# A change to a kernel

A Trainium2 kernel in raw Bass. Each change is traced through the code before it is run; then its result is given, and at the end why.

## The inputs

From the reference program:

~~~python
D_MODEL = 1024
BATCH = 1
SEQ = 2048
DEPTH = 1
GRID_W = 64
FNET_GROUPS = 4
FNET_GROUP_DIM = 128
FNET_WIDTH = FNET_GROUPS * FNET_GROUP_DIM
NA_HEADS = 8
NA_HEAD_DIM = 64
NA_WIDTH = NA_HEADS * NA_HEAD_DIM
NA_ROW_WIN = 8
NA_COL_WIN = 16
RPB_ROWS = 2 * NA_ROW_WIN - 1
RPB_COLS = 2 * NA_COL_WIN - 1
N_BRANCHES = 2
IN_WIDTH = FNET_WIDTH + 3 * NA_WIDTH + N_BRANCHES * D_MODEL
D_FF = 2816
CONV_W = 3
RMS_EPS = 1e-6
kernel_name = "fnet_natten_gated_hybrid_encoder"
_drawn_inputs = setup_inputs
def setup_inputs(seed: int = 0) -> dict:
    key = jax.random.key(seed)
    ks = jax.random.split(key, 16)
    f32 = jnp.float32
    L, D = DEPTH, D_MODEL
    nrm = lambda k, shape, scale: jax.random.normal(k, shape, f32) * scale
    return {
        "x": jax.random.normal(ks[0], (BATCH, SEQ, D), f32),
        "norm1_g": 1.0 + nrm(ks[1], (L, D), 0.05),
        "w_in": nrm(ks[2], (L, D, IN_WIDTH), D ** -0.5),
        "b_gate": nrm(ks[3], (L, N_BRANCHES, D), 0.1),
        "rpb": nrm(ks[4], (L, NA_HEADS, RPB_ROWS, RPB_COLS), 0.5),
        "w_fa": nrm(ks[5], (L, FNET_WIDTH, D), FNET_WIDTH ** -0.5),
        "w_nb": nrm(ks[6], (L, NA_WIDTH, D), NA_WIDTH ** -0.5),
        "w_out": nrm(ks[7], (L, D, D), D ** -0.5),
        "norm2_g": 1.0 + nrm(ks[8], (L, D), 0.05),
        "w_up": nrm(ks[9], (L, D, 2 * D_FF), D ** -0.5),
        "conv_w": nrm(ks[10], (L, CONV_W, 2 * D_FF), CONV_W ** -0.5),
        "conv_b": nrm(ks[11], (L, 2 * D_FF), 0.02),
        "w_down": nrm(ks[12], (L, D_FF, D), D_FF ** -0.5),
        "final_g": 1.0 + nrm(ks[13], (D,), 0.05),
    }
def setup_inputs(seed=0):
    import zlib
    import numpy as np
    out = dict(_drawn_inputs(seed))
    spreads = {}
    factors = {'b_gate': 3.641, 'conv_b': 4.155}
    for name, (base, spread) in spreads.items():
        noise = np.random.default_rng([zlib.crc32(name.encode()), seed]).standard_normal(out[name].shape)
        drawn = base * np.exp(spread * noise) if base else spread * noise
        out[name] = __import__('jax').numpy.asarray(drawn.astype(out[name].dtype))
    for name, factor in factors.items():
        out[name] = (out[name] * factor).astype(out[name].dtype)
    return out
~~~

## The kernel

This version passes the check below. Parts that the changes do not touch are left out, as marked.

~~~python
from contextlib import ExitStack
import numpy as np
import concourse.bass as bass
from concourse import mybir
F32 = mybir.dt.float32
F32R = mybir.dt.float32r
BF16 = mybir.dt.bfloat16
ALU = mybir.AluOpType
ACT = mybir.ActivationFunctionType
AX = mybir.AxisListType
P = 128
D = 1024
SEQ = 2048
KD = D // P
NTOK = SEQ // P
BLK = 512
NBLK = SEQ // BLK
TPB = BLK // P
GRID_W = 64
FNET_GROUPS, FNET_DIM = 4, 128
FNET_W = FNET_GROUPS * FNET_DIM
HEADS, HEAD_DIM = 8, 64
NA_W = HEADS * HEAD_DIM
ROW_WIN, COL_WIN = 8, 16
D_FF = 2816
EPS = 1e-6
BANKS = 8
QR, QC = 8, 16
def f32(ap):
    return ap.bitcast(F32)
SPLIT = ((0, 0), (0, 1), (1, 0))
def at_least(engine, sem, value):
    if value > 0:
        engine.wait_ge(sem, value)
class Pool:
    def __init__(self, nc, ctx, tag):
        self.nc, self.ctx, self.tag = nc, ctx, tag
    def sb(self, name, shape, dt=F32):
        return self.ctx.enter_context(self.nc.sbuf_tensor(f"{self.tag}_{name}", shape, dt))
    def banks(self):
        return self.ctx.enter_context(self.nc.psum_tensor(f"{self.tag}_psum", [P, BANKS, BLK], F32))
    def sem(self, name):
        return self.ctx.enter_context(self.nc.semaphore(f"{self.tag}_{name}"))
    def sems(self, name, n):
        return [self.sem(f"{name}{i}") for i in range(n)]
KEPT = 4
LOW = 2 * KD * BLK + 2 * KEPT * KD * P
def kept_tokens(low):
    return low[:, 0:2 * KD * BLK].rearrange("p (a k t) -> p a k t", a=2, k=KD)
def kept_weights(low):
    return low[:, 2 * KD * BLK:LOW].rearrange("p (a s k q) -> p a s k q", a=2, s=KEPT, k=KD)
def raw_queries(raw):
    return (raw[:, i * SEQ:(i + 1) * SEQ].rearrange("p (r c) -> p r c", c=GRID_W) for i in range(2))
ROWS = SEQ // GRID_W
KR, KC = 16, 32
TI, TJ = ROWS // QR, GRID_W // QC
ROW0 = [min(max(QR * i - ROW_WIN // 2, 0), ROWS - KR) for i in range(TI)]
COL0 = [min(max(QC * j - COL_WIN // 2, 0), GRID_W - KC) for j in range(TJ)]
KIND = [0, 1, 1, 2]
KINDS = 3
NEAR_R, REL_R, REL_C = 31, 46, 64
PAD_R, PAD_C = 8, 16
# ... lines 63 to 69 stand in the diff
ROW_PIECES = (
    ((0, 3, 0, KR, BASE_R[0] - (QR - 1)), (3, QR, ROW_WIN, KR, BASE_R[0] - (QR - 1)), (3, QR, 0, ROW_WIN, NEAR_R)),
    ((0, QR, 0, KR, BASE_R[1] - (QR - 1)),),
    ((3, QR, 0, KR, BASE_R[2] - (QR - 1)), (0, 3, 0, ROW_WIN, BASE_R[2] - (QR - 1)), (0, 3, ROW_WIN, KR, NEAR_R - ROW_WIN)),
)
NEG = -1.0e30
def input_phase(nc, const_in, step, steps, low, raw, x, w_in, norm_g, b_gate, eye, rpb, mask, u_out, qT_out, v_out, kT_out, gT_out, gate_w,
                padded, shifted):
    RAW, STAGES, XS = 2, 4, 2
    with ExitStack() as ctx:
        m = Pool(nc, ctx, "in")
        hA = m.sb("hA", [P, 2, KD, SEQ - BLK], F32R)
        w = m.sb("w", [P, 2, 2, KD, P], F32R)
        hB, keep = kept_tokens(low), kept_weights(low)
        wraw = raw[:, 0:RAW * D].rearrange("p (i k q) -> p i k q", i=RAW, k=KD)
        stage = raw[:, RAW * D:RAW * D + STAGES * BLK].rearrange("p (i t) -> p i t", i=STAGES)
        xt = m.sb("xt", [P, XS, D])
        square = m.sb("square", [P, D], BF16)
        ident = m.sb("ident", [P, P])
        gain = m.sb("gain", [P, D])
        gbias = m.sb("gbias", [P, 2 * KD])
        sumsq = m.sb("sumsq", [P, NTOK])
        mean = m.sb("mean", [P, NTOK])
        root = m.sb("root", [P, NTOK])
        rstd = m.sb("rstd", [P, NTOK])
        corr = m.sb("corr", [P, NTOK])
        scale = m.sb("scale", [P, NTOK])
        ps = m.banks()
        x_in = m.sems("x_in", XS)
        sumsq_done = m.sem("sumsq_done")
        mean_done = m.sem("mean_done")
        root_done = m.sem("root_done")
        x_scaled = m.sem("x_scaled")
        x_turned = m.sem("x_turned")
        head_done = m.sem("head_done")
        tail_done = m.sem("tail_done")
        w_in_raw = m.sems("w_in_raw", RAW)
        w_head = m.sem("w_head")
        w_tail = m.sem("w_tail")
        mm_done = m.sem("mm_done")
        evac_done = m.sem("evac_done")
        stored = m.sems("stored", STAGES)
        gate_stored = m.sem("gate_stored")
        padded_in = m.sem("padded_in")
        UQVK = 16
        NG = 16
        src_tile = [0, 1, 2, 3, 4, 5, 6, 7, 12, 13, 14, 15, 8, 9, 10, 11]
        slot = [0, 1, 2, 3, 4, 5, 4, 5, 0, 1, 2, 3, 4, 5, 4, 5]
        GB = NBLK - 1
        NS = NG - KEPT
        slot += [4 + t % 2 for t in range(NS)] + [t for t in range(KEPT)]
        free_at = [0, 0, 0, 0, 0, 0, 20, 24, 16, 16, 16, 16, 28, 32, 52, 56, 60, 64]
        GATES = 16 + 16 + 16 + 16
        free_at += [GATES + GB * (t - 1) for t in range(2, NS)] + [48] * KEPT
        def half(part, t):
            return w[:, part, slot[t] - KEPT] if slot[t] >= KEPT else keep[:, part, slot[t]]
        def hT(part, k, t0, width):
            if t0 >= SEQ - BLK:
                return hB[:, part, k, t0 - (SEQ - BLK):t0 - (SEQ - BLK) + width]
            return hA[:, part, k, t0:t0 + width]
        def rows(part, ks, t):
            if t * P >= SEQ - BLK:
                return hB[:, part, ks, t * P - (SEQ - BLK):(t + 1) * P - (SEQ - BLK)]
            return hA[:, part, ks, t * P:(t + 1) * P]
        def bank(n):
            return 4 + n % 4 if n < NTOK else n % BANKS
        block = ctx.enter_context(nc.Block())
        @block.sync
        def _(sp):
            def load_w(t):
                if t >= RAW:
                    sp.wait_ge(w_tail, t - RAW + 1)
                sp.dma_start(wraw[:, t % RAW], w_in[src_tile[t]]).then_inc(w_in_raw[t % RAW], 16)
            def store(n, dst):
                sp.wait_ge(evac_done, n + 1)
                sp.dma_start(dst, stage[:, n % STAGES]).then_inc(stored[n % STAGES], 16)
            def store_u(n):
                sp.wait_ge(evac_done, n + 1)
                sp.dma_start(u_out[:, :, n].rearrange("h b c -> b h c"),
                             stage[:, n % STAGES].rearrange("p (h c) -> p h c", h=FNET_GROUPS)
# ... lines 150 to 198 left out
            def insert(full_c, full_r):
                c, nc_ = (0, RPB_C) if full_c else (COL_WIN - 1 - COL_WIN // 2, COL_WIN)
# ... lines 201 to 295 left out
        def _(act):
# ... lines 297 to 328 left out
            for _ in range(16):
                act.wait_ge(mm_done, n + 1)
                act.wait_ge(stored[n % STAGES], 16 * (n // STAGES))
                nc.scalar.activation(stage[:, n % STAGES].rearrange("p (j b c) -> p j b c", b=QR, c=QC),
                                     ps[:, n % BANKS].rearrange("p (b j c) -> p j b c", b=QR, c=QC)[:, :, ::-1],
# ... lines 334 to 399 left out
def fourier_phase(nc, step, steps, low, raw, qk_in, qT, kT, u, pos_table, chan_table, fnT_out, gate_w, b_gate, gT_out):
# ... lines 401 to 407 left out
    c1, c2, c3 = (float(np.cos(np.pi * i / 8)) for i in (1, 2, 3))
# ... lines 409 to 413 left out
    with ExitStack() as ctx:
# ... lines 415 to 500 left out
        def _(dve):
# ... lines 502 to 512 left out
            def dft16(h):
# ... lines 514 to 541 left out
                mac(tmp[:, 2], mn[:, 2], c3 / c1, mn[:, 0])
                mac(tmp[:, 3], mn[:, 2], -c1 / c3, mn[:, 0])
                mac(tmp[:, 4], mn[:, 4], c2, t[:, 4])
                mac(tmp[:, 5], mn[:, 4], c2, t[:, 4], ALU.subtract)
                mac(tmp[:, 6], mn[:, 5], -c3 / c1, mn[:, 3])
                n = mac(tmp[:, 7], mn[:, 3], c3 / c1, mn[:, 5])
                after(n)
                mac(y[:, 1], tmp[:, 2], c1, tmp[:, 0])
                mac(y[:, 7], tmp[:, 2], -c1, tmp[:, 0])
                mac(y[:, 3], tmp[:, 3], c3, tmp[:, 1])
                mac(y[:, 5], tmp[:, 3], -c3, tmp[:, 1])
                mac(y[:, 9], tmp[:, 7], c1, tmp[:, 4])
                mac(y[:, 15], tmp[:, 7], c1, tmp[:, 4], ALU.subtract)
                mac(y[:, 11], tmp[:, 6], c1, tmp[:, 5])
                n = mac(y[:, 13], tmp[:, 6], c1, tmp[:, 5], ALU.subtract)
# ... lines 557 to 667 left out
                    last.then_inc(gate_mm, 1)
            def positions(g):
                pe.wait_ge(tab_tail, 2)
                pe.wait_ge(y_tail, 2 * g + 2)
                for j in range(XB):
                    n = USES * g + j
                    claim(n)
                    for d in range(2 * j, min(2 * j + 2, ND)):
                        parts = [d] if d in (0, 8) else [d, 8 + d]
                        mms = [(i, a, b) for i in parts for a, b in SPLIT]
                        for q, (i, a, b) in enumerate(mms):
                            last = nc.tensor.matmul(ps[:, n % FB, (d % 2) * 256:(d % 2) * 256 + 256],
                                                    Y[:, a, i, 0:P], tab[:, b, i],
                                                    start=(q == 0), stop=(q == len(mms) - 1))
                    last.then_inc(x_mm, 1)
            def channels(g):
                pe.wait_ge(x_tail, XB * (g + 1))
                for q, (d, w) in enumerate(DS):
                    for r in range(2):
                        n = USES * g + XB + 2 * q + r
                        claim(n)
                        for i, (a, b) in enumerate(SPLIT):
                            last = nc.tensor.matmul(ps[:, n % FB, 0:w * P], ctab[:, a, r], X[:, b, d:d + w, r],
                                                    start=(i == 0), stop=(i == 2))
                    last.then_inc(out_mm, 1)
            gates(0, 1, 2, 3, 4)
            positions(0)
            gates(5, 6)
            channels(0)
            positions(1)
            gates(7, 8, 9)
            channels(1)
            gates(10)
            positions(2)
            gates(11, 12)
            channels(2)
            gates(13)
            positions(3)
            gates(14)
            channels(3)
            gates(15)
def fourier_tables():
    A, N = SEQ // P, SEQ
    b, c = np.arange(P)[:, None], np.arange(P)[None, :]
    pos = np.zeros((P, A, 2 * P), np.float64)
    for d in range(A // 2 + 1):
        th = 2 * np.pi * ((b * (A * c + d)) % N) / N
        pos[:, d] = np.concatenate([np.cos(th), -np.sin(th)], 1)
        if 0 < d < 8:
            sign = 1.0 if d == 6 else -1.0
            pos[:, 8 + d] = sign * np.concatenate([np.sin(th), np.cos(th)], 1)
    th = 2 * np.pi * ((b * c) % FNET_DIM) / FNET_DIM
    chan = np.stack([np.cos(th), np.sin(th)], 1)
    return pos.astype(np.float32), chan.astype(np.float32)
def window_mask():
    return np.full((P, 2 * HEADS * REL_R * REL_C // P), NEG, np.float32)
def attention_phase(nc, const_in, low, raw, qk_in, qT, kT, v, shifted, eye, atT_out):
    KT = KR * KC // P
    VG = ROWS // 4
    TILES = TI * TJ
    N = HEADS * TILES
    NB = KINDS * KINDS
    PARTS = 4
    SB, PTB, OB, TB = (0, 1, 2), (3, 4), (5, 6), 7
    with ExitStack() as ctx:
        m = Pool(nc, ctx, "at")
        qraw, kraw = raw_queries(raw)
        size = 2 * SEQ
        qs, kh, kl = (low[:, i * size:(i + 1) * size].rearrange("p (h r c) -> p h r c", h=2, c=GRID_W)
                      for i in range(3))
        vs = m.sb("vs", [P, 2, VG * TJ, HEAD_DIM])
        bias = m.sb("bias", [P, 2, NB, KR * KC])
        neg = m.sb("neg", [P, 3, KR * KC])
        prob = m.sb("prob", [P, 3, KR * KC])
        pT = m.sb("pT", [P, 3, KT, P])
        o = m.sb("o", [P, 2, TILES, 2 * HEAD_DIM])
        atT = m.sb("atT", [P, ROWS, GRID_W])
        ident = m.sb("ident", [P, P])
        negmax = m.sb("negmax", [P, N])
        total = m.sb("total", [P, N])
# ... lines 748 to 753 stand in the diff
        turned, evac, stored = m.sem("turned"), m.sem("evac"), m.sem("stored")
        def whole(h):
            return h + 2
        def where(n):
            h, t = divmod(n, TILES)
            return h, t, t // TJ, t % TJ
        def turn_at(n):
            pair, t = divmod(n, 2 * TILES)
            if pair and t in (3, 5, 7, 9):
                return pair - 1, (t - 3) // 2
            return None
        block = ctx.enter_context(nc.Block())
        @block.sync
        def _(sp):
            sp.dma_start(ident[:, :], eye).then_inc(const_in, 16)
            def load_bias(h, i):
                for j in range(KINDS):
                    rows = shifted[j, h]
                    for r0, r1, k0, k1, base in ROW_PIECES[i]:
                        src = bass.AP(rows.tensor, rows.offset + (base + r0 + k0) * KC,
                                      [[KC, r1 - r0], [REL_R * KC, QC], [1, (k1 - k0) * KC]])
                        sp.dma_start(bias[r0 * QC:r1 * QC, h % 2, i * KINDS + j, k0 * KC:k1 * KC], src
                                     ).then_inc(bias_in[h % 2][i], 16)
            def load_values(h):
                run = VG * HEAD_DIM
                for j in range(TJ):
                    rows = v[h]
                    src = bass.AP(rows.tensor, rows.offset + COL0[j] * run, [[GRID_W * run, 4], [run, KC], [1, run]])
                    sp.dma_start(vs[:, h % 2, j * VG:(j + 1) * VG].rearrange("p g d -> p (g d)"), src
                                 ).then_inc(v_in[h % 2], 16)
            def load(h):
                if h:
                    sp.wait_ge(q_tail, whole(h - 1))
                    sp.wait_ge(k_tail, whole(h - 1))
                    for half in range(2):
                        for dst, src in ((qraw, qT), (kraw, kT)):
                            sp.dma_start(dst[half * HEAD_DIM:(half + 1) * HEAD_DIM].rearrange("p r c -> p (r c)"),
                                         src[h * HEAD_DIM:(h + 1) * HEAD_DIM, :]).then_inc(qk_in, 16)
                if h >= 2:
                    sp.wait_ge(s_red, TILES * (h - 1))
                if h == 0:
                    load_bias(0, 0)
                    load_values(0)
                    load_bias(0, 1)
                    load_bias(0, 2)
                    return
                for i in range(KINDS):
                    load_bias(h, i)
                if h >= 2:
                    sp.wait_ge(o_mm, TILES * (h - 1))
                load_values(h)
            def store(pair):
                sp.wait_ge(evac, 4 * (pair + 1))
                sp.dma_start(atT_out[pair * P:(pair + 1) * P, :], atT[:, :]).then_inc(stored, 16)
            for h in range(HEADS):
                load(h)
                if h >= 4 and h % 2 == 0:
                    store((h - 4) // 2)
            for pair in range((HEADS - 3) // 2, HEADS // 2):
                store(pair)
            sp.wait_ge(stored, 16 * (HEADS // 2))
        @block.gpsimd
        def _(pool):
            G = nc.gpsimd
            up = slice(HEAD_DIM, P)
            for rows, heads in ((slice(0, QR), 3), (slice(QR, ROWS), 2 * PARTS)):
                pool.wait_ge(qk_heads, heads)
                if heads > 3:
                    pool.wait_ge(q_tail, 1)
                G.tensor_tensor(qs[up, 0, rows], qraw[up, rows], f32(qs[up, 0, rows]), ALU.subtract).then_inc(q_tail, 1)
            pool.wait_ge(q_tail, whole(0))
            for h in range(1, HEADS):
                s = h % 2
                pool.wait_ge(qk_heads, 2 * PARTS * h + PARTS)
                if h > 1:
                    pool.wait_ge(k_tail, whole(h - 1))
                G.tensor_tensor(qs[up, s], qraw[up], f32(qs[up, s]), ALU.subtract).then_inc(q_tail, 1)
                pool.wait_ge(qk_heads, 2 * PARTS * (h + 1))
                pool.wait_ge(q_tail, whole(h))
                G.tensor_tensor(kl[:, s], kraw[:, :], f32(kh[:, s]), ALU.subtract).then_inc(k_tail, 1)
        @block.vector
        def _(dve):
            V = nc.vector
            def reduce(n):
# ... lines 838 to 844 stand in the diff
                                       in1=bias[:, h % 2, kind], scale=-1.0, scalar=3.0e38,
                                       op0=ALU.add, op1=ALU.min, accum_out=negmax[:, n:n + 1]).then_inc(s_red, 1)
            def copy(n):
                dve.wait_ge(pT_mm, n + 1)
                if n >= 3:
                    dve.wait_ge(o_mm, n - 2)
                V.tensor_copy(pT[:, n % 3], ps[:, PTB[n % 2]].rearrange("p (k q) -> p k q", k=KT)).then_inc(pT_copied, 1)
            def invert(n):
                dve.wait_ge(p_exp, n + 1)
                V.reciprocal(inverse[:, n:n + 1], total[:, n:n + 1]).then_inc(inverted, 1)
            def first_k_tail(rows, heads):
                dve.wait_ge(qk_heads, heads)
                V.tensor_tensor(kl[:, 0, rows], kraw[:, rows], f32(kh[:, 0, rows]), ALU.subtract).then_inc(k_tail, 1)
            first_k_tail(slice(0, KR), 2)
            first_k_tail(slice(KR, ROWS), 5)
            for n in range(-4, N):
                if 0 <= n + 3 < N:
                    reduce(n + 3)
                if 0 <= n + 1 < N:
                    copy(n + 1)
                    invert(n + 1)
        @block.scalar
        def _(act):
            def qk_head(h, part):
                s = h % 2
                r = slice(part % PARTS * ROWS // PARTS, (part % PARTS + 1) * ROWS // PARTS)
                if part == (0 if h else PARTS):
                    act.wait_ge(qk_in, 64 * (h + 1))
                    if h >= 2:
                        act.wait_ge(s_mm, TILES * (h - 1))
                dst = (qs, kh)[part // PARTS]
                src = (qraw, kraw)[part // PARTS]
                nc.scalar.activation(dst[:, s, r], src[:, r], ACT.Copy).then_inc(qk_heads, 1)
            def exp(n):
                act.wait_ge(s_red, n + 1)
                if n >= 3:
                    act.wait_ge(pT_mm, n - 2)
                nc.scalar.activation(prob[:, n % 3], neg[:, n % 3], ACT.Exp, scale=-1.0, bias=negmax[:, n:n + 1],
                                     accum_out=total[:, n:n + 1]).then_inc(p_exp, 1)
            def divide(n):
                h, t, _, _ = where(n)
                act.wait_ge(o_mm, n + 1)
                act.wait_ge(inverted, n + 1)
                pair = h // 2
                if pair >= 2 and h % 2 == 0 and t == 0:
                    act.wait_ge(turned, 4 * (pair - 1))
                nc.scalar.activation(o[:, pair % 2, t, (h % 2) * HEAD_DIM:(h % 2 + 1) * HEAD_DIM],
                                     ps[:, OB[n % 2], 0:HEAD_DIM], ACT.Copy,
                                     scale=inverse[:, n:n + 1]).then_inc(o_done, 1)
            def turn(pair, i):
                act.wait_ge(turned, 4 * pair + i + 1)
                if pair and i == 0:
                    act.wait_ge(stored, 16 * pair)
                nc.scalar.activation(
                    atT[:, i * QR:(i + 1) * QR].rearrange("p b (j c) -> p j b c", c=QC),
                    ps[:, TB].rearrange("p (j b c) -> p j b c", b=QR, c=QC)[:, :, ::-1], ACT.Copy).then_inc(evac, 1)
            for part in (PARTS, PARTS + 1, 0, PARTS + 2, PARTS + 3, 1, 2, 3):
                qk_head(0, part)
            for n in range(-4, N + 1):
                h, t, _, _ = where(max(n, 0))
                if n >= 1:
                    divide(n - 1)
                if 0 <= n + 3 < N:
                    exp(n + 3)
                if 0 <= n < N:
                    if n and turn_at(n - 1):
                        turn(*turn_at(n - 1))
                    if h + 1 < HEADS and t < 2 * PARTS:
                        qk_head(h + 1, t)
            for i in range(TI):
                turn(HEADS // 2 - 1, i)
        @block.tensor
        def _(pe):
            def scores(n):
                h, t, i, j = where(n)
                if n == 0:
                    pe.wait_ge(q_tail, 1)
                    pe.wait_ge(k_tail, 1)
                elif t == 0 or n == TJ:
                    pe.wait_ge(q_tail, whole(h))
# ... lines 925 to 972 left out
def mixer_output_phase(nc, const_in, step, steps, x, fnT, atT, gT, w_mix, w_out, norm_g, eye, x2_out, hT_out):
# ... lines 974 to 976 left out
    with ExitStack() as ctx:
# ... lines 978 to 1023 left out
        def loads(b, s):
# ... lines 1025 to 1027 left out
        def _(sp):
# ... lines 1029 to 1048 left out
            for b in range(NBLK):
                for s in range(KD):
# ... lines 1051 to 1056 left out
                    for _ in range(loads(b, s)):
# ... lines 1058 to 1069 left out
        def _(pool):
# ... lines 1071 to 1087 left out
            for b in range(NBLK):
                for s in range(KD):
                    w_tails(loads(b, s))
# ... lines 1091 to 1094 left out
        def _(dve):
# ... lines 1096 to 1153 left out
            for b in range(NBLK):
                for s in range(KD):
                    w_heads(b, s, loads(b, s))
# ... lines 1157 to 1253 left out
def conv_ffn_phase(nc, const_in, step, steps, x2, hT, w_up, w_down, conv, final_g, hid_d, split_d, out):
# ... lines 1255 to 1271 left out
    with ExitStack() as ctx:
# ... lines 1273 to 1301 left out
        p_mm, first_in, u_done = m.sem("p_mm"), m.sem("first_in"), m.sem("u_done")
# ... lines 1303 to 1529 left out
        def _(dve):
# ... lines 1531 to 1566 left out
            def u_two(n):
                dve.wait_ge(first_in, n + 1)
# ... lines 1569 to 1714 left out
        def _(act):
# ... lines 1716 to 1742 left out
            def first_product(n):
# ... lines 1744 to 1746 left out
                nc.scalar.activation(c[:, n % 2, VAL, 0:BLK], bank(n, X), ACT.Copy).then_inc(first_in, 1)
# ... lines 1748 to 1819 left out
        def _(pe):
            def bank_free(n, j):
                if n == 0:
                    return
                if j == Y:
                    pe.wait_ge(first_in, n)
# ... lines 1826 to 1863 left out
            def down(b, r, half):
# ... lines 1865 to 1869 left out
                for t in range(TPB):
                    if r == 0:
                        if b == 0:
                            if half == 0:
                                pe.wait_ge(first_in, PASS)
# ... lines 1875 to 1891 left out
def encoder_layer(nc, x, w_in, norm1_g, b_gate, rpb, w_mix, w_out, norm2_g, w_up, w_down, conv, final_g,
# ... lines 1893 to 1901 left out
    shifted = scratch("shifted", KINDS, HEADS, QC, REL_R, KC)
# ... lines 1903 to 1955 left out
~~~

## The check

Each version is built for the chip and then run in the instruction-level simulator with its race detector on. The run must end, and the outputs must be finite and agree with the reference within bounds. A version can fail by a data race, a semaphore race, a deadlock, NaN or inf, wrong values, a read of memory that it has not written, or a refusal by the build. The simulator fills memory that was never written with NaN and refuses most reads of bytes that still belong to an earlier tile.

## Change 1, to the kernel above

~~~diff
--- before.py
+++ after.py
@@ -63,7 +63,7 @@
 BASE_R = [ROW0[i] - QR * i + ROW_WIN - 1 + PAD_R for i in (0, 1, 3)]
 BASE_C = [COL0[j] - QC * j + COL_WIN - 1 + PAD_C for j in (0, 1, 3)]
 RPB_R, RPB_C = 2 * ROW_WIN - 1, 2 * COL_WIN - 1
-FULL_C = [(c0, c1, k) for c0, c1, k in ((0, COL_WIN // 2, 0), (0, 0, 0), (COL_WIN // 2 + 1, QC, COL_WIN))]
+FULL_C = ((0, COL_WIN // 2, 0), (0, 0, 0), (COL_WIN // 2 + 1, QC, COL_WIN))
 SHIFTS = [piece for j in range(KINDS) for c in range(QC)
           for piece in (((j, c, 0, 0, KC),) if not FULL_C[j][0] <= c < FULL_C[j][1] else
                         ((j, c, 1, FULL_C[j][2], COL_WIN), (j, c, 0, COL_WIN - FULL_C[j][2], COL_WIN)))]
@@ -748,6 +748,7 @@
         inverse = m.sb("inverse", [P, N])
         ps = m.banks()
         v_in, bias_in = m.sems("v_in", 2), [m.sems(f"bias_in{i}_", KINDS) for i in range(2)]
+        first_in = m.sem("first_in")
         qk_heads, q_tail, k_tail = (m.sem(x) for x in ("qk_heads", "q_tail", "k_tail"))
         s_mm, s_red, p_exp, pT_mm, pT_copied, o_mm, inverted, o_done = (
             m.sem(x) for x in ("s_mm", "s_red", "p_exp", "pT_mm", "pT_copied", "o_mm", "inverted", "o_done"))
@@ -838,7 +839,13 @@
                 h, t, i, j = where(n)
                 dve.wait_ge(s_mm, n + 1)
                 kind = KIND[i] * KINDS + KIND[j]
-                dve.wait_ge(bias_in[h % 2][KIND[i]], 16 * KINDS * len(ROW_PIECES[KIND[i]]) * (h // 2 + 1))
+                if n == 0:
+                    dve.wait_ge(first_in, 16 * len(ROW_PIECES[0]))
+                else:
+                    loads = KINDS * len(ROW_PIECES[KIND[i]]) * (h // 2 + 1)
+                    if h % 2 == 0 and KIND[i] == 0:
+                        loads -= len(ROW_PIECES[0])
+                    dve.wait_ge(bias_in[h % 2][KIND[i]], 16 * loads)
                 if n >= 3:
                     dve.wait_ge(p_exp, n - 2)
                 V.tensor_tensor_reduce(out=neg[:, n % 3], in0=ps[:, SB[n % 3]],
~~~

### Trace

1. The diff, hunk by hunk.
 - Hunk 1: `FULL_C` changes from a list comprehension to a literal tuple of three triples. `SHIFTS` reads it.
 - Hunk 2: `first_in = m.sem("first_in")` is added in `attention_phase`. It is one semaphore under tag "at".
 - Hunk 3: in `reduce(n)`, the wait on `bias_in[h % 2][KIND[i]]` is split. For n == 0 it becomes a wait on `first_in`. For other n it is `bias_in` with a count lowered by `len(ROW_PIECES[0])` when h is even and `KIND[i] == 0`.
 - No hunk touches a tile, bank, shape or DMA.

2. Hunk 1: do the values differ? The comprehension yields `(0, 8, 0), (0, 0, 0), (9, 16, 16)`. The tuple yields the same triples, since `COL_WIN // 2` is 8, `QC` is 16 and `COL_WIN` is 16. `SHIFTS` only indexes `FULL_C[j][0..2]`, which a tuple supports. Same numbers, so this closes.

3. Hunk 2: is there room for the semaphore? The phase's printed declarations hold `v_in` 2, `bias_in` 2 × 3 = 6, three head/tail semaphores, eight in the tuple, `turned`, `evac`, `stored`, and `const_in` and `qk_in` from outside. One more is far below the 256 per NeuronCore the Trainium skill gives. The name carries the tag "at". The `first_in` in `conv_ffn_phase` is a local of another function, made from that phase's own `m`. The two are distinct objects, so the conv phase's `.then_inc(first_in, 1)` cannot reach this one.

4. Hunk 3, n == 0: the wait is `dve.wait_ge(first_in, 16 * len(ROW_PIECES[0]))`. `ROW_PIECES[0]` has three pieces, so the value is 48. Who increments the attention phase's `first_in`? The intent is evidently that the first three DMAs of `load_bias(0, 0)` (j = 0) do. The printed `load_bias` ends every DMA with `.then_inc(bias_in[h % 2][i], 16)`, for every h, i and j. No hunk alters that line.

5. Could another engine raise it? In the phase, sync increments `const_in`, `bias_in`, `v_in`, `qk_in` and `stored`. GpSimd increments `q_tail` and `k_tail`. Vector increments `s_red`, `pT_copied`, `inverted` and `k_tail`. Scalar increments `qk_heads`, `p_exp`, `o_done` and `evac`. The rest of the tensor program is left out, but those lines are unchanged, and before hunk 2 the phase had no `first_in` to name. An unchanged line in `attention_phase` therefore cannot increment the new object. Its count stays at 0 against a wait for 48.

6. Is the wait reached? Vector runs `first_k_tail` twice, on `qk_heads` 2 and 5, which the scalar program supplies from its first eight `qk_head` calls. The loop starts at n = -4: n + 3 = -1 and n + 1 = -3, so nothing runs. At n = -3, n + 3 = 0 calls `reduce(0)`. It waits for `s_mm` 1 (the scores of tile 0), then for `first_in` 48. Both come from the top of the loop, with no branch around them.

7. What stalls behind it? `s_red` stays 0. Scalar's first `exp(0)` waits `s_red` 1 at n = -3. No `p_exp` follows, so no `inverted`. Vector never reaches `copy(0)`, so `pT_copied` stays 0 too. Sync issues `load(0)` and can issue head 1's loads, then `load(2)` waits `s_red >= TILES * 1` = 16 and stops. The final `sp.wait_ge(stored, 64)` is never reached. Nothing in this chain can raise `first_in`.

8. The other branch of hunk 3, briefly. For h = 0, i = 0, n = 1 the count is 3 × 3 × 1 - 3 = 6, so the wait is 96. `load_bias(0, 0)` still issues nine DMAs on `bias_in[0][0]`, reaching 144. Would 96 be sound? Any mix of partial completions of the nine DMAs can sum to 96, since each engine posts its own +1, as the Trainium skill's DMA page warns. The tile's piece might not have landed, so the wait would be met by differing increments. That is a second fault, but it lies behind the n == 0 wait and is never executed.

9. Middle and last trips: n = 64 has h = 4, i = 0, giving 9 × 3 - 3 = 24 loads, 384 against an issued 432; n = 127 has h = 7, i = 3, kind 2, unlowered at 3 × 3 × 4 = 36, 576. Neither is reached.

10. Weighing: the unsatisfiable wait at `reduce(0)` is certain on every schedule and is met first. The lowered counts would be a possible race only after it. The forecast is a hang, with the vector engine waiting for `first_in` to reach 48 while nothing increments it.

Verdict before the run: it deadlocks (chance of passing: 2 in 100).

### Result

The version deadlocked.

~~~text
DeadlockException: Deadlock detected!
simulate(): machine quiescent with 34 timeline(s) still parked — deadlock:
  core 0 I-5696: parked on SemWait { wait: SyncWait { sync_type: semaphore, id: 158, ant_name: Some("at_q_tail"), wait_mode: sem_ge_imm, wait_value: Some(3), wait_reg: None }, receive_overhead_ns: 0 }
  core 0 I-5911: parked on SemWait { wait: SyncWait { sync_type: semaphore, id: 157, ant_name: Some("at_qk_heads"), wait_mode: sem_ge_imm, wait_value: Some(12), wait_reg: None }, receive_overhead_ns: 35 }
  core 0 I-5959: parked on SemWait { wait: SyncWait { sync_type: semaphore, id: 156, ant_name: Some("at_first_in"), wait_mode: sem_ge_imm, wait_value: Some(48), wait_reg: None }, receive_overhead_ns: 7 }
  core 0 I-7115: parked on SemWait { wait: SyncWait { sync_type: semaphore, id: 161, ant_name: Some("at_s_red"), wait_mode: sem_ge_imm, wait_value: Some(1), wait_reg: None }, receive_overhead_ns: 8 }
[cut]
~~~

## Trying a fix

Steps 4 and 5 found this fault: `at_first_in`, parked at `wait_value: Some(48)`, is the wait in `reduce(0)`, and no line increments it. The scalar wait for `at_s_red` 1 follows. The three j = 0 DMAs of `load_bias(0, 0)` must increment `first_in` instead of `bias_in[0][0]`.

~~~diff
--- before.py
+++ after.py
@@ -775,5 +775,5 @@
                                       [[KC, r1 - r0], [REL_R * KC, QC], [1, (k1 - k0) * KC]])
                         sp.dma_start(bias[r0 * QC:r1 * QC, h % 2, i * KINDS + j, k0 * KC:k1 * KC], src
-                                     ).then_inc(bias_in[h % 2][i], 16)
+                                     ).then_inc(bias_in[h % 2][i] if h or i or j else first_in, 16)
             def load_values(h):
                 run = VG * HEAD_DIM
~~~

The three DMAs of h = i = j = 0 give `first_in` exactly 48. `bias_in[0][0]` then gets six DMAs, 96, for head 0, and nine for each later even head, so the lowered counts 96, 240, 384 and 528 are full totals. This also closes the partial-count race of step 8. Head 2 reloads only after `s_red` 16. The remaining risk is a left-out line that waits on the old `bias_in` count, which is unlikely. Chance of passing: 95 in 100.

The patched version passed the check.

The run confirms that the three redirected increments end the hang and that the lowered counts hold in the simulator; the patched version was not run on a chip. The patch cures the fault and gives up nothing of the change: `reduce(0)` still waits only for its own pieces. No other printed place needs mending. That no left-out line waits on the old `bias_in` count was a guess. The tuple form of `FULL_C` was not tested alone.

## Why change 1 failed

The deciding rule, that a wait needs enough increments on the same semaphore, comes from the code and the message. Before the change these lines were safe because `reduce(n)` waited on the semaphore that `load_bias` increments, each time for every DMA issued on it up to that head.

On a chip the semaphore would likewise never rise, so the kernel would hang (not run).

The trace in hindsight. The forecast was right, by the real cause. Steps 4 to 6 decided it.

Step 7 is false in "`load(2)` waits `s_red >= TILES * 1` = 16 and stops". `load(2)` first meets `sp.wait_ge(q_tail, whole(h - 1))`, value 3, while `q_tail` stands at 2; the message shows a park on 3.

Step 8's second fault, a wait for 96 against 144 issued, was real by the code but hidden behind the hang, so no run showed it. The patched version lacks it, as six DMAs give exactly 96. Step 6's `s_mm` 1 rested partly on left-out tensor lines; the park on `first_in` settles that it was met.

To carry over. When a change moves a wait onto a new semaphore and lowers the old one's counts, check that the matching increments moved too: here both the never-met 48 and the 96 against 144 came from one unchanged `.then_inc`.
